# A change to a kernel

A Trainium2 kernel in raw Bass. Each change is traced through the code before it is run; then its result is given, and at the end why.

## The inputs

From the reference program:

~~~python
D_MODEL = 1024
BATCH = 1
SEQ = 512
DEPTH = 2
DEC_BATCH = 8
DEC_SEQ = 1
PAST_LEN = 4096
PAGE_SIZE = 128
N_AB = (DEPTH + 1) // 2
N_C = DEPTH // 2
EPS = 1e-6
D_A = D_MODEL // 2
CONV_W = 31
H_B = 4
D_BV = D_MODEL // 2
D_BK = D_BV // 2
DK_B = D_BK // H_B
DV_B = D_BV // H_B
GATE_RANK = 16
GATE_TAU = 16.0
GLA_CHUNK = 64
D_IN_AB = 2 * D_A + 2 * D_BK + 2 * D_BV + GATE_RANK
H_C = 16
D_NOPE = 64
D_ROPE = 32
D_V = 64
R_Q = 384
R_KV = 256
D_IN_C = R_Q + R_KV + D_ROPE
ROPE_BASE = 10000.0
MLA_SCALE = (D_NOPE + D_ROPE) ** -0.5
Q_BLOCK = 128
H_P = 8
N_KEYS = 128
N_EXPERTS = N_KEYS * N_KEYS
D_KEY = 256
D_HALF = D_KEY // 2
TOPK = 16
PEER_BLOCK = 128
kernel_name = 'hybrid_conv_gla_mla_peer_step'
~~~

The reference program's inputs, by name, type and shape:

~~~text
x_prompt: float32 [1, 512, 1024]
x_sample: float32 [8, 1, 1024]
cache_ckv: float32 [1, 320, 128, 256]
cache_kpe: float32 [1, 320, 128, 32]
state_conv: float32 [1, 8, 30, 512]
state_gla: float32 [1, 8, 4, 64, 128]
page_table: int32 [8, 32]
ab_norm: float32 [1, 1024]
ab_w_in: float32 [1, 1024, 2576]
conv_w: float32 [1, 31, 512]
conv_b: float32 [1, 512]
conv_ln_g: float32 [1, 512]
conv_ln_b: float32 [1, 512]
gla_w_gate: float32 [1, 16, 256]
gla_b_gate: float32 [1, 256]
gla_head_g: float32 [1, 128]
ab_w_out: float32 [1, 1024, 1024]
c_norm: float32 [1, 1024]
c_w_in: float32 [1, 1024, 672]
c_q_norm: float32 [1, 384]
c_kv_norm: float32 [1, 256]
c_w_q_b: float32 [1, 384, 1536]
c_w_uk: float32 [1, 256, 16, 64]
c_w_uv: float32 [1, 256, 16, 64]
c_w_out: float32 [1, 1024, 1024]
ffn_norm: float32 [2, 1024]
peer_w_q: float32 [2, 1024, 2048]
peer_keys: float32 [2, 8, 2, 128, 128]
peer_u: float32 [2, 16384, 1024]
peer_v: float32 [2, 16384, 1024]
final_norm: float32 [1024]
~~~

## The kernel

This version passes the check below. Parts that the changes do not touch are left out, as marked.

~~~python
from contextlib import ExitStack
import itertools
import numpy as np
import concourse.bass as bass
from concourse import mybir
F32 = mybir.dt.float32
I32 = mybir.dt.int32
U32 = mybir.dt.uint32
ALU = mybir.AluOpType
ACT = mybir.ActivationFunctionType
AX = mybir.AxisListType
D_MODEL, SEQ, DEC_BATCH, PAST_LEN, PAGE = 1024, 512, 8, 4096, 128
EPS = 1e-6
D_A, CONV_W, H_B, D_BV, D_BK, DK_B, DV_B, GATE_RANK = 512, 31, 4, 512, 256, 64, 128, 16
GATE_TAU = 16.0
D_IN_AB = 2 * D_A + 2 * D_BK + 2 * D_BV + GATE_RANK
H_C, D_NOPE, D_ROPE, D_V, R_Q, R_KV = 16, 64, 32, 64, 384, 256
# ... lines 18 to 20 left out
H_P, N_KEYS, D_KEY, D_HALF, TOPK = 8, 128, 256, 128, 16
N_EXPERTS = N_KEYS * N_KEYS
KC = D_MODEL // 128
# ... lines 24 to 33 left out
def bc(ap, shape):
    return ap.to_broadcast(shape)
# ... lines 36 to 40 left out
    def sem(name):
        made.append(nc.alloc_semaphore(prefix + name))
        return made[-1]
# ... lines 44 to 46 left out
K_AT, Q_AT, V_AT = 2 * D_A + D_BK, 2 * D_A, 2 * D_A + 2 * D_BK
PADDED = SEQ + 32
def even_layer(nc, w, out, ident, x_sb):
    with ExitStack() as ctx:
        def sb(name, shape, dt=F32):
            return ctx.enter_context(nc.sbuf_tensor("a_" + name, shape, dt))
        sem = signals(nc, ctx, "a_")
        w_in = sb("w_in", [128, KC, D_IN_AB])
        w_out = w_in[:, :, 0:D_MODEL]
# ... lines 56 to 67 left out
        def state(c, g, rows=slice(0, 128)):
# ... lines 69 to 85 left out
        own_row = sb("own_row", [128, DEC_BATCH])
# ... lines 87 to 119 left out
        ps = [ctx.enter_context(nc.psum_tensor(f"a_ps{i}", [128, 1024], F32)) for i in range(4)]
        half = TOK // 2
# ... lines 122 to 157 left out
        N_SMALL = 6
# ... lines 159 to 563 left out
        def _(pe):
# ... lines 565 to 629 left out
            def sample_rows():
                pe.wait_ge(gate_act, 4)
                for k in range(KC):
                    for j in range(4):
                        src = w_in[:, k, V_AT:V_AT + D_MODEL].rearrange("p (a j v) -> p j a v", a=2, j=4)[:, j]
                        last = nc.tensor.matmul(ps[3][32 * j:32 * j + 32, 0:256], xT[:, k, SEQ:PADDED], src, start=(k == 0), stop=(k == KC - 1))
                last.then_inc(smp_rows_ps, 1)
            def level(l):
# ... lines 638 to 643 left out
                for cp in range(2):
# ... lines 645 to 647 left out
                    for c in (2 * cp, 2 * cp + 1):
                        for h in range(H_B):
                            rows = slice(64 * (h % 2), 64 * (h % 2) + 64)
# ... lines 651 to 653 left out
            def turn_keys():
# ... lines 655 to 660 left out
                for h in range(H_B):
                    rows = slice(64 * (h % 2), 64 * (h % 2) + 64)
# ... lines 663 to 673 left out
            def outputs(t):
# ... lines 675 to 678 left out
                for h in range(H_B):
                    rows = slice(64 * (h % 2), 64 * (h % 2) + 64)
# ... lines 681 to 702 left out
            def sample_outer(g):
# ... lines 704 to 709 left out
                for b in range(2):
                    for h in (2 * g, 2 * g + 1):
                        at, rows = slice(32 * h, 32 * h + DEC_BATCH), slice(64 * (h % 2), 64 * (h % 2) + 64)
# ... lines 713 to 715 left out
            def sample_read():
                pe.wait_ge(skv_used, 2)
                pe.wait_ge(q_own_ready, 2)
                for b in range(DEC_BATCH):
                    for h in range(H_B):
                        rows = slice(64 * (h % 2), 64 * (h % 2) + 64)
# ... lines 722 to 830 left out
RING = 8
GROUP = 2
# ... lines 833 to 840 left out
def peer_layer(nc, w, layer, ident, x_sb, out=None):
    with ExitStack() as ctx:
        def sb(name, shape, dt=F32):
            return ctx.enter_context(nc.sbuf_tensor(f"p{layer}_{name}", shape, dt))
        def psum(name, shape):
            return ctx.enter_context(nc.psum_tensor(f"p{layer}_{name}", shape, F32))
        sem = signals(nc, ctx, f"p{layer}_")
        rows = sb("rows", [128, RING, 2 * D_MODEL])
        w_q = sb("w_q", [128, H_P, KC, D_KEY])
        keysT = sb("keysT", [128, 2 * H_P * N_KEYS])
        gain = sb("gain", [128, D_MODEL])
        eps = sb("eps", [128, 1])
        iota16 = sb("iota16", [128, TOPK])
        spread = sb("spread", [DEC_BATCH, 128])
        own_row = sb("own_row", [128, DEC_BATCH])
        low_half = sb("low_half", [128, 2])
# ... lines 857 to 897 left out
        turn = psum("turn", [128, D_MODEL])
        q_bank = psum("q_bank", [128, 512])
        s_bank = psum("s_bank", [128, 512])
# ... lines 901 to 916 left out
        SMP_SLOT = TOPK * SMP_AT
# ... lines 918 to 925 left out
        def _(sp):
# ... lines 927 to 935 left out
            if out:
# ... lines 937 to 939 left out
                for e, t in enumerate(END_ORDER):
                    sp.wait_ge(y_ready, e + 1)
                    dst = out["y_prompt"][0, 128 * t:128 * t + 128, :] if t < NT else out["y_sample"][:, 0, :]
# ... lines 943 to 945 left out
        def _(pool):
# ... lines 947 to 950 left out
            def gather(slot, at):
                if slot >= RING:
                    pool.wait_ge(rows_used, slot - RING + 1)
                nc.gpsimd.indirect_dma_start(out=rows[:, slot % RING, :], out_offset=None, in_=w[f"peer_uv{layer}"],
                                             in_offset=bass.IndirectOffsetOnAxis(ap=at, axis=0)).then_inc(rows_in[slot % RING], 16)
# ... lines 956 to 969 left out
        def _(act):
# ... lines 971 to 986 left out
            def smp_xT_out():
                act.wait_ge(smp_xT_ps, 1)
                act.wait_ge(zeroed, 2)
                src = turn[:, :].rearrange("p (k n) -> p k n", k=KC)[:, :, 0:DEC_BATCH]
# ... lines 991 to 1109 left out
        def _(dve):
# ... lines 1111 to 1240 left out
            def sample_slots():
                for g in range(H_P // GROUP):
                    slot = SMP_SLOT + GROUP * g
# ... lines 1244 to 1263 left out
            for n in range(NW):
# ... lines 1265 to 1270 left out
                for g in range(GROUPS):
                    slot = first_slot(n) + GROUP * g
# ... lines 1273 to 1313 left out
        def _(pe):
# ... lines 1315 to 1393 left out
            for n in range(NW):
# ... lines 1395 to 1401 left out
                for g in range(GROUPS):
# ... lines 1403 to 1415 left out
                    if g == 4 and n in (SMP_FIRST, SMP_SECOND):
                        transpose_q(smp_query_no(n - SMP_FIRST))
# ... lines 1418 to 1429 stand in the diff
            return ctx.enter_context(nc.sbuf_tensor("c_" + name, shape, dt))
        sem = signals(nc, ctx, "c_")
        N_IN = KC * D_IN_C
        NU = H_C * NT
        arena = sb("arena", [128, N_IN + 4 * D_MODEL])
# ... lines 1435 to 1437 left out
        w_out = arena[:, 0:KC * D_MODEL].rearrange("p (k n) -> p k n", k=KC)
# ... lines 1439 to 1442 left out
        past, carved = smp["past"], itertools.accumulate((0, H_C * SEQ, 3 * H_C * 128, 2 * NT * SEQ, NT * H_C * D_V, 4 * SEQ, 3 * SEQ, 3 * SEQ))
        kT_at, wqx_at, pT_at0, v_at, sm_at, qT_at, cqT_at, carved_end = carved
        kT = past[:, kT_at:wqx_at].rearrange("p (h n) -> p h n", h=H_C)
        w_qx = past[:, wqx_at:pT_at0].rearrange("p (k n) -> p k n", k=3)
        v = past[:, v_at:sm_at].rearrange("p (t n) -> p t n", t=NT)
        sm = past[:, sm_at:qT_at].rearrange("p (b n) -> p b n", b=4)
# ... lines 1449 to 1458 stand in the diff
        cos2 = sb("cos2", [128, NT + 1, D_ROPE])
        sin2 = sb("sin2", [128, NT + 1, D_ROPE])
        turn_q = sb("turn_q", [128, 2, SEQ])
        mask = sb("mask", [128, SEQ])
# ... lines 1463 to 1466 left out
        ckvT = latent[:, 0:2 * SEQ].rearrange("p (c n) -> p c n", c=2)
        cq = latent[:, 2 * SEQ:2 * SEQ + 2 * R_Q].rearrange("p (b n) -> p b n", b=2)
# ... lines 1469 to 1474 stand in the diff
        rot = sb("rot", [128, 2, D_ROPE])
        rot_q = sb("rot_q", [128, 2, 4, D_ROPE])
        cqT_smp = sb("cqT_smp", [128, 3, 32])
        junk = past[:, sm_at:qT_at]
        low = sb("low", [128, 4])
        sums = sb("sums", [128, 4])
        ps = [ctx.enter_context(nc.psum_tensor(f"c_ps{i}", [128, 1024], F32)) for i in range(4)]
# ... lines 1482 to 1484 left out
        small_in, norm_in, table_in, table_ready, ids_ps, ids_ready, wqx_in, wuk_in, wuv_in, wout_in = sem("small_in"), sem("norm_in"), sem("table_in"), sem("table_ready"), sem("ids_ps"), sem("ids_ready"), sem("wqx_in"), sem("wuk_in"), sem("wuv_in"), sem("wout_in")
# ... lines 1486 to 1491 left out
        s_ps, max_ready, e_ready, sum_inv, p_ready, pT_ps, pT_ready, pv_ps, o_used, y_ps, y_used = (sem(n) for n in (
            "s_ps", "max_ready", "e_ready", "sum_inv", "p_ready", "pT_ps", "pT_ready", "pv_ps", "o_used", "y_ps", "y_used"))
# ... lines 1494 to 1500 stand in the diff
            return ps[0] if t % 2 == 0 else ps[2]
        def k_at(g):
            return ps[3] if g % 2 == 0 else ps[2]
        @block.sync
        def _(sp):
# ... lines 1506 to 1517 stand in the diff
            sp.dma_start(w_qx, w["w_qx"].rearrange("(k p) n -> p k n", p=128)).then_inc(wqx_in, 16)
            for t in range(NT + 1):
# ... lines 1520 to 1528 left out
            sp.dma_start(w_out, w["c_w_out"][0].rearrange("(k p) n -> p k n", p=128)).then_inc(wout_in, 16)
            sp.wait_ge(stores[0], 32 * (NT // 2 + 1))
            sp.wait_ge(stores[1], 32 * (NT // 2))
        @block.gpsimd
        def _(pool):
# ... lines 1534 to 1540 stand in the diff
            pool.wait_ge(pT_ps, NU)
            pool.wait_ge(pv_ps, H_C // 2)
            for b in range(PAST_BUFS):
                gather_past(nc, w, smp, b)
        @block.scalar
        def _(act):
            def mean_square(t):
# ... lines 1548 to 1551 left out
                nc.scalar.activation(xs[0:n, t % 2, :], x_sb[0:n, t, :], ACT.Square, scale=D_MODEL ** -0.5, accum_out=rstd[0:n, t % 2:t % 2 + 1]).then_inc(sq_ready, 1)
                act.wait_ge(sq_ready, t + 1)
                nc.scalar.activation(rstd[0:n, t % 2:t % 2 + 1], rstd[0:n, t % 2:t % 2 + 1], ACT.Sqrt, bias=eps[0:n, :]).then_inc(root_ready, 1)
            def latent_squares(t):
# ... lines 1556 to 1560 left out
                nc.scalar.activation(junk[0:n, 512:512 + R_KV], z_at(t)[0:n, 512:512 + R_KV], ACT.Square, scale=R_KV ** -0.5, accum_out=rstd2[0:n, t % 2, 1:2]).then_inc(zsq_ready, 1)
                act.wait_ge(zsq_ready, t + 1)
                nc.scalar.activation(rstd2[0:n, t % 2, :], rstd2[0:n, t % 2, :], ACT.Sqrt, bias=eps[0:n, :]).then_inc(zroot_ready, 1)
            def latent_out(t):
                act.wait_ge(latT_ps, t + 1)
                lat, rope = ps[1][:, 512:768].rearrange("p (c n) -> p c n", c=2), ps[1][:, 768:896]
                if t == NT:
                    nc.scalar.copy(smp["ckvT"][:], lat[:, :, 0:DEC_BATCH])
                    nc.scalar.copy(smp["kpeT"][:], rope[0:32, 0:DEC_BATCH]).then_inc(rope_copied, 2)
# ... lines 1570 to 1625 left out
        def _(dve):
# ... lines 1627 to 1655 left out
            def cq_out(t):
                n = rows_of(t)
                dve.wait_ge(latT_ps, t + 1)
                dst = cqT[:, :, cols_of(t)] if t < NT else cqT_smp[:, :, 0:n]
# ... lines 1660 to 1663 left out
            def sample_rope():
# ... lines 1665 to 1667 left out
                nc.vector.tensor_tensor(rot_q[:, 0], qs[:, :, 64:96], bc(cos2[:, NT, :].unsqueeze(1), [128, 4, D_ROPE]), ALU.mult).then_inc(qp_step, 1)
                nc.vector.tensor_tensor(rot_q[:, 1], qs[:, :, 96:128], bc(sin2[:, NT, :].unsqueeze(1), [128, 4, D_ROPE]), ALU.mult).then_inc(qp_step, 1)
                dve.wait_ge(qp_step, 2)
                nc.vector.tensor_tensor(smp["qp4"][:], bc(rot_q[:, 0].unsqueeze(2), [128, 4, 4, D_ROPE]), bc(rot_q[:, 1].unsqueeze(2), [128, 4, 4, D_ROPE]), ALU.add).then_inc(qp_step, 1)
            def q_out(h):
# ... lines 1673 to 1675 left out
                nc.vector.tensor_tensor(qT[:, h % 3, :], ps[1][:, 0:512], turn_q[:, h % 2, :], ALU.mult).then_inc(q_ready, 1)
            def masked_max(i):
# ... lines 1678 to 1681 left out
                nc.vector.tensor_tensor_reduce(sm[:, i % 4, 0:keys], s_at[i % 4][:, 0:keys], mask[:, SEQ - keys:SEQ], -MLA_SCALE, 3.0e38,
                                               ALU.add, ALU.min, low[:, i % 4:i % 4 + 1]).then_inc(max_ready, 1)
# ... lines 1684 to 1687 left out
                dve.wait_ge(sum_inv, i + 1)
                nc.vector.tensor_scalar(sm[:, i % 4, 0:keys], sm[:, i % 4, 0:keys], sums[:, i % 4:i % 4 + 1], None, ALU.mult).then_inc(p_ready, 1)
            def o_out(a):
# ... lines 1691 to 1700 stand in the diff
            turn_in(1)
            dve.wait_ge(small_in, 16 * N_SMALL)
            dve.wait_ge(consts, 3)
# ... lines 1704 to 1742 left out
        def _(pe):
# ... lines 1744 to 1795 left out
            def sample_queries():
# ... lines 1797 to 1799 left out
                for part in range(2):
                    for k in range(3):
                        for j in range(4):
                            dst = qs_at[32 * j:32 * j + 32].rearrange("p (i o n) -> p i o n", i=4, o=2)[:, :, part ^ (j % 2)]
                            src = w_qx[:, k].rearrange("p (i j o n) -> p j i o n", i=4, j=4, o=2)[:, j, :, part]
# ... lines 1805 to 1835 left out
            def weighted(a):
# ... lines 1837 to 1841 left out
                for b in range(NT):
                    for odd in range(2):
                        h, at = 2 * a + odd, (P_STRIDE + 128) * b
                        last = nc.tensor.matmul(o_at[64 * odd:64 * odd + 64, 128 * b:SEQ], v[:, b, 64 * h:64 * h + 64], p_at[h % 3][:, at:at + SEQ - 128 * b],
# ... lines 1846 to 1854 stand in the diff
            turn_rows(2)
            turn_latents(0)
# ... lines 1857 to 1890 left out
            for t in range(NT):
# ... lines 1892 to 1895 left out
                for b in range(2):
                    for k in range(KC):
                        if b == 0 and t == 0 and k == KC - 1:
                            pe.wait_ge(o_used, H_C // 2)
                        last = nc.tensor.matmul(ps[t % 2][:, 512 * b:512 * b + 512], oT[:, k, cols_of(t)], w_out[:, k, 512 * b:512 * b + 512], start=(k == 0), stop=(k == KC - 1))
                last.then_inc(y_ps, 1)
def latent_sample(nc, w, ident, x_sb, smp):
    B, NQ = DEC_BATCH, 4
    BUFS, KEYS_8, PIECES = PAST_BUFS, PAST_PIECE, PAST_PIECES
# ... lines 1905 to 1911 stand in the diff
            return ctx.enter_context(nc.sbuf_tensor("d_" + name, shape, dt))
        sem = signals(nc, ctx, "d_")
# ... lines 1914 to 1936 stand in the diff
        self_pT = sb("self_pT", [128, M])
        m1 = sb("m1", [128, 2])
        mx = sb("mx", [1, M])
        nmx = sb("nmx", [1, 4, M])
        nbias = sb("nbias", [128, 1])
        sums = sb("sums", [128, 2])
# ... lines 1943 to 1948 left out
        turn = [ctx.enter_context(nc.psum_tensor(f"d_turn{i}", [128, 1024], F32)) for i in range(2)]
        s_bank = ctx.enter_context(nc.psum_tensor("d_s", [128, 2 * KEYS], F32))
        m_bank = ctx.enter_context(nc.psum_tensor("d_m", [128, 512], F32))
# ... lines 1952 to 1954 left out
        def group(j):
            return slice(M * j, M * j + M)
# ... lines 1957 to 1959 left out
        qnT_ps, qnT_ready, ql_ps, ql_ready, qp_ps, qp_ready, self_ps, self_ready = (sem(n) for n in (
            "qnT_ps", "qnT_ready", "ql_ps", "ql_ready", "qp_ps", "qp_ready", "self_ps", "self_ready"))
        turn_ps, turn_act, turn_dve, s_ps = sem("turn_ps"), sem("turn_act"), sem("turn_dve"), sem("s_ps")
        max_ready, m1_ready, m1T_ps, mx_ready, nmx_ready, bias_ps, bias_ready, e_ready, self_e_ready = (sem(n) for n in (
            "max_ready", "m1_ready", "m1T_ps", "mx_ready", "nmx_ready", "bias_ps", "bias_ready", "e_ready", "self_e_ready"))
        self_turn_ps, self_pT_ready, total_ps, total_ready, inv_ready, o_ps, o_used, fold_ps, olT_ready = (sem(n) for n in (
# ... lines 1966 to 1984 stand in the diff
            sp.dma_start(fold[:], w["fold"]).then_inc(fold_in, 16)
            sp.dma_start(fold_h[:], w["fold_h"]).then_inc(fold_in, 16)
            sp.wait_ge(ql_ps, 1)
            sp.dma_start(w_uv, w["c_w_uv"][0].rearrange("(k p) h n -> p k (h n)", p=128)).then_inc(uv_in, 16)
            sp.wait_ge(o_ps, B - 2)
            sp.dma_start(w_out, w["c_w_out"][0].rearrange("(k p) n -> p k n", p=128)).then_inc(wout_in, 16)
        @block.gpsimd
        def _(pool):
# ... lines 1993 to 1995 left out
            for b in range(BUFS, B):
                pool.wait_ge(o_ps, b - BUFS + 1)
                gather_past(nc, w, smp, b)
        @block.scalar
        def _(act):
            act.wait_ge(qnT_ps, 1)
            for odd in range(2):
                rows = slice(64 * odd, 64 * odd + 64)
                nc.scalar.copy(qnT[rows].rearrange("p (i j) b -> p i j b", j=2),
                               turn[1][rows, 512:1024].rearrange("p (i j o n) -> p o i j n", i=4, j=2, o=2)[:, odd, :, :, 0:B]).then_inc(qnT_ready, 1)
            def latent_queries_out():
                act.wait_ge(ql_ps, 1)
                for twin in range(2):
                    for odd in range(2):
                        nc.scalar.copy(qlT[:, :, :, H_C * twin:H_C * twin + H_C].rearrange("p c b (a o) -> p o c a b", o=2)[:, odd],
                                       s_bank[:, 512 * odd:512 * odd + 128].rearrange("p (c a b) -> p c a b", c=2, a=8)).then_inc(ql_ready, 1)
# ... lines 2012 to 2016 left out
            def exps(b):
# ... lines 2018 to 2024 left out
                nc.scalar.activation(sc[:], s_bank[:, :], ACT.Exp, bias=nbias[:], scale=MLA_SCALE, accum_out=sums[:, 0:1]).then_inc(e_ready, 1)
                nc.scalar.activation(self_e[:, 0:B], self_s[:, b, :], ACT.Exp, bias=nbias[:], scale=MLA_SCALE, accum_out=sums[:, 1:2]).then_inc(self_e_ready, 1)
            def weights_out(b):
                for half in range(2):
                    act.wait_ge(turn_ps, turn_count(*weights_use(b), half))
                    nc.scalar.copy(pT[:, NQ * half:NQ * half + NQ, :].rearrange("p g n -> p (g n)"), bank(1, half)).then_inc(turn_act, 1)
                act.wait_ge(self_turn_ps, b + 1)
                nc.scalar.copy(self_pT[:], self_turned[:, 0:M]).then_inc(self_pT_ready, 1)
# ... lines 2033 to 2048 left out
            for j in range(4):
                nc.scalar.copy(y_row[:, 256 * j:256 * j + 256], turn[0][32 * j:32 * j + B, 0:256]).then_inc(y_rows, 1)
        @block.vector
        def _(dve):
            dve.wait_ge(qp_ps, 1)
            src = turn[1][:, 0:512].rearrange("p (h n) -> p n h", h=H_C)[:, 0:B]
# ... lines 2055 to 2070 stand in the diff
                    nc.vector.tensor_copy(buf(g)[:, half, :], bank(0, half)).then_inc(turn_dve, 1)
            def partial_max(b):
                dve.wait_ge(s_ps, 2 * (b + 1))
                nc.vector.tensor_reduce(m1[:, 0:1], s_bank[:, :], AX.X, ALU.max).then_inc(max_ready, 1)
# ... lines 2075 to 2078 left out
            def largest(b):
# ... lines 2080 to 2084 left out
                nc.vector.tensor_scalar(nmx[:], bc(mx[:].unsqueeze(1), [1, 4, M]), -MLA_SCALE, None, ALU.mult).then_inc(nmx_ready, 1)
            def normed(b):
                dve.wait_ge(total_ps, b + 1)
                nc.vector.tensor_reduce(total[:], total_cols, AX.X, ALU.add).then_inc(total_ready, 1)
# ... lines 2089 to 2093 left out
                    dve.wait_ge(fold_ps, b)
                nc.vector.tensor_scalar(o_n[:], o_bank[:, 0:R_KV], inv[:], None, ALU.mult).then_inc(o_used, 1)
            def folded(b):
# ... lines 2097 to 2103 stand in the diff
                if b:
                    largest(b - 1)
                page_out(b, 3)
# ... lines 2107 to 2117 left out
            for n in range(2):
                dve.wait_ge(y_rows, 2 * n + 2)
                at = slice(512 * n, 512 * n + 512)
                nc.vector.tensor_tensor(x_sb[0:B, NT, at], x_sb[0:B, NT, at], y_row[:, at], ALU.add).then_inc(y_used, 1)
        @block.tensor
        def _(pe):
# ... lines 2124 to 2129 left out
            def latent_queries():
                pe.wait_ge(uk_in, 16)
                for h in range(H_C):
                    rows = slice(64 * (h % 2), 64 * (h % 2) + 64)
# ... lines 2134 to 2137 left out
            def self_scores():
                pe.wait_ge(ql_ready, 4)
                for b in range(B):
                    dst = m_bank[0:M, b:b + 1]
                    for c in range(2):
                        nc.tensor.matmul(dst, qlT[:, c, b, :], smp["ckvT"][:, c, b:b + 1], start=(c == 0), stop=False)
                    last = nc.tensor.matmul(dst, qp_self[:, b, :], smp["kpeT"][:, b:b + 1], start=False, stop=True)
# ... lines 2145 to 2183 stand in the diff
                if b:
                    pe.wait_ge(olT_ready, b)
                nc.tensor.transpose(m1_row, m1[:, 1:2], ident[:]).then_inc(m1T_ps, 1)
# ... lines 2187 to 2191 left out
            def turn_weights(b):
                pe.wait_ge(e_ready, b + 1)
                for half in range(2):
# ... lines 2195 to 2197 left out
                    last.then_inc(turn_ps, 1)
# ... lines 2199 to 2201 left out
                nc.tensor.transpose(self_turned, self_e[:], ident[:]).then_inc(self_turn_ps, 1)
            def total_sums(b):
# ... lines 2204 to 2206 left out
                nc.tensor.matmul(total_cols, fold[:], sums[:], start=True, stop=True).then_inc(total_ps, 1)
            def weighted(b):
# ... lines 2209 to 2212 left out
                for q in range(G):
                    for j in range(4):
                        slot = NQ * (4 * (q // 4) + j) + q % 4
                        nc.tensor.matmul(o_bank[group(j), 0:R_KV], pT[:, q, group(j)], latent(b, slot), start=(q == 0), stop=(q == G - 1 and j > 0))
                nc.tensor.matmul(o_bank[group(0), 0:R_KV], self_pT[:], smp_rows(b), start=False, stop=True).then_inc(o_ps, 1)
            def smp_rows(b):
                return smp["ckv"][:]
            def fold_heads(b):
                pe.wait_ge(o_used, b + 1)
                if b:
                    pe.wait_ge(olT_ready, b)
                for c in range(2):
# ... lines 2225 to 2231 stand in the diff
                turn_pages(b, 0)
                if b == 0:
                    latent_queries()
# ... lines 2235 to 2268 left out
            for h in range(H_C):
                rows = slice(64 * (h % 2), 64 * (h % 2) + 64)
# ... lines 2271 to 2275 left out
            for k in range(KC):
                for j in range(4):
                    last = nc.tensor.matmul(turn[0][32 * j:32 * j + B, 0:256], oT[:, k, :], w_out[:, k, 256 * j:256 * j + 256], start=(k == 0), stop=(k == KC - 1))
# ... lines 2279 to 2290 stand in the diff
    p = np.arange(128)
    masks = np.zeros((128, LEVELS + 1, 128), np.int32)
    for l in range(LEVELS):
# ... lines 2294 to 2299 left out
    inv = np.power(np.float32(ROPE_BASE), -np.arange(D_ROPE // 2, dtype=np.float32) / np.float32(D_ROPE // 2)).astype(np.float32)
    ang = (pos[:, :, None] * inv).astype(np.float32)
    cos, sin = np.cos(ang).astype(np.float32), np.sin(ang).astype(np.float32)
    c = np.ascontiguousarray(np.concatenate([cos, cos], axis=2)[:, 0:NT].transpose(2, 1, 0)).reshape(D_ROPE, SEQ)
    s = np.ascontiguousarray(np.concatenate([-sin, sin], axis=2)[:, 0:NT].transpose(2, 1, 0)).reshape(D_ROPE, SEQ)
    one = np.ones((D_ROPE, SEQ), np.float32)
# ... lines 2306 to 2312 stand in the diff
            "own_row32": (p[:, None] % 32 == np.arange(DEC_BATCH)[None, :]).astype(np.float32),
            "own_col32": np.tile(np.eye(DEC_BATCH, 32, dtype=np.float32)[None], (128, 1, 1)),
            "iota16": np.tile(np.arange(TOPK, dtype=np.float32), (128, 1)),
            "spread": (p[None, :] // TOPK == np.arange(DEC_BATCH)[:, None]).astype(np.float32),
# ... lines 2317 to 2323 stand in the diff
    def query_columns():
        q = a["c_w_q_b"][0].reshape(R_Q, H_C // 2, 2, D_NOPE + D_ROPE)
        nope, pe = q[..., :D_NOPE], q[..., D_NOPE:]
        turned = np.concatenate([pe[..., 16:], pe[..., :16]], axis=-1)
        even, odd = np.concatenate([nope, pe, turned], axis=-1)[:, :, 0], np.concatenate([pe, turned, nope], axis=-1)[:, :, 1]
        return np.ascontiguousarray(np.stack([even, odd], axis=2)).reshape(R_Q, H_C * 128)
    def low_rows(g):
        rows = np.zeros((4, 32, D_BK), g.dtype)
        rows[:, 32 - GATE_RANK:] = g
        return rows.reshape(128, D_BK)
    return {
# ... lines 2335 to 2338 left out
        "chan_cols": lambda: np.ascontiguousarray(np.stack([cols(a[n][0]) for n in ("conv_b", "conv_ln_g", "conv_ln_b")], axis=1)),
        "gate_b_cols": lambda: cols(a["gla_b_gate"][0]),
        "c_norm_cols": lambda: cols(a["c_norm"][0]),
        "q_norm_cols": lambda: cols(a["c_q_norm"][0]),
        "w_ukT": lambda: np.ascontiguousarray(a["c_w_uk"][0].reshape(R_KV, H_C // 2, 128).transpose(2, 1, 0)),
        "w_q_heads": lambda: np.ascontiguousarray(a["peer_w_q"].reshape(2, KC, 128, H_P, D_KEY).transpose(0, 2, 3, 1, 4)),
# ... lines 2345 to 2351 stand in the diff
def program(nc, w, out):
    with ExitStack() as ctx:
        ident = ctx.enter_context(nc.sbuf_tensor("ident", [128, 128], F32))
        x_sb = ctx.enter_context(nc.sbuf_tensor("x_sb", [128, NT + 1, D_MODEL], F32))
        even_layer(nc, w, out, ident, x_sb)
        peer_layer(nc, w, 0, ident, x_sb)
        with ExitStack() as odd:
            smp = sample_buffers(nc, odd)
# ... lines 2360 to 2366 stand in the diff
         "new_conv_prompt": (1, 1, PAD, D_A), "new_conv_sample": (1, DEC_BATCH, PAD, D_A),
         "new_gla_prompt": (1, 1, H_B, DK_B, DV_B), "new_gla_sample": (1, DEC_BATCH, H_B, DK_B, DV_B)}
# ... lines 2369 to 2373 left out
    arrays.update((k, a) for k, a in constants().items() if k in _USED)
    arrays.update((k, f()) for k, f in laid_out({n: np.asarray(a) for n, a in inputs.items()}).items() if k in _USED)
# ... lines 2376 to 2381 left out
~~~

## The check

Each version is built for the chip and then run in the instruction-level simulator with its race detector on. The run must end, and the outputs must be finite and agree with the reference within bounds. A version can fail by a data race, a semaphore race, a deadlock, NaN or inf, wrong values, a read of memory that it has not written, or a refusal by the build. The simulator fills memory that was never written with NaN and refuses most reads of bytes that still belong to an earlier tile. The race detector takes semaphore waits and drains, with what follows from them, as order. Queue order serves between TensorE's matmuls and transposes, except in the row-tile case below; on another engine it does not order a compute instruction's write after an earlier compute instruction's read, whatever the distance. It also counts as data races, when nothing orders them, two engines on one PSUM bank and 32-partition quadrant, reads included; two matmuls from different row tiles of one tiling mode into one bank and quadrant; and two Pool instructions in which different Q7 cores both read or both write the same 16 partitions, the cores being counted from each operand's start partition. A wait on an engine's compute instruction covers its earlier compute instructions. Most reads of SBUF or PSUM bytes last written under another tensor's name are refused, padding included.

## Change 1, to the kernel above

~~~diff
--- before.py
+++ after.py
@@ -1418,12 +1418,17 @@
                     if g == 6 and n == SMP_SECOND:
                         smp_scores()
 def gather_past(nc, w, smp, b):
-    at = smp["past"][:].rearrange("p (b g r) -> p b g r", b=PAST_BUFS, g=PAST_PIECES)[:, b % PAST_BUFS]
+    at = smp["past"][:].rearrange("p (b n) -> p b n", b=PAST_BUFS)[:, b % PAST_BUFS]
     for g in range(PAST_PIECES):
         piece = PAST_PIECES * b + g
-        nc.gpsimd.indirect_dma_start(out=at[:, g, :], out_offset=None, in_=w["cache_rows"],
+        nc.gpsimd.indirect_dma_start(out=at[:, LATENT * g:LATENT * g + LATENT], out_offset=None, in_=w["cache_rows"],
                                      in_offset=bass.IndirectOffsetOnAxis(ap=smp["row_ids"][:, piece:piece + 1], axis=0)
                                      ).then_inc(smp["past_in"][b % PAST_BUFS][g], 16)
+    for i in range(PAST_PIECE):
+        col, to = DEC_BATCH * PAST_PIECES + PAST_PIECE * b + i, LATENT * PAST_PIECES + 128 * i
+        nc.gpsimd.indirect_dma_start(out=at[:, to:to + 128], out_offset=None, in_=w["cache_kpeT"],
+                                     in_offset=bass.IndirectOffsetOnAxis(ap=smp["row_ids"][:, col:col + 1], axis=0)
+                                     ).then_inc(smp["rope_in"][b % PAST_BUFS], 16)
 def latent_projections(nc, w, out, ident, x_sb, smp):
     with ExitStack() as ctx:
         def sb(name, shape, dt=F32):
@@ -1449,10 +1454,10 @@
         qT = past[:, qT_at:cqT_at].rearrange("p (b n) -> p b n", b=3)
         cqT = past[:, cqT_at:carved_end].rearrange("p (c n) -> p c n", c=3)
         NB = DEC_BATCH * PAST_PIECES
-        table = sb("table", [PAST_PIECE, NB], I32)
-        table_f = sb("table_f", [PAST_PIECE, NB])
-        spread = sb("spread", [PAST_PIECE, 128])
-        part = sb("part", [128, 1])
+        NR = DEC_BATCH * PAST_PIECE
+        PIECE_AT = slice(32, 32 + PAST_PIECES)
+        table = sb("table", [32 + PAST_PIECES, NR], I32)
+        part = sb("part", [128, 2])
         norm_col = sb("norm_col", [128, KC])
         qn_col = sb("qn_col", [128, 3])
         kv_gain = sb("kv_gain", [128, R_KV])
@@ -1469,6 +1474,8 @@
         P_STRIDE = SEQ - 128
         P_ROWS = P_STRIDE * (NT - 1) + SEQ
         p_at = [past[:, pT_at0:pT_at0 + P_ROWS], past[:, pT_at0 + P_ROWS:pT_at0 + 2 * P_ROWS], latent[:, 0:P_ROWS]]
+        table_f = past[0:32 + PAST_PIECES, pT_at0 + 2 * P_ROWS:pT_at0 + 2 * P_ROWS + NR]
+        spread = past[0:32 + PAST_PIECES, pT_at0 + 2 * P_ROWS + NR:pT_at0 + 2 * P_ROWS + NR + 128]
         ckv = sb("ckv", [128, 2, R_KV])
         kz = sb("kz", [128, 2, 4, D_ROPE])
         kraw = sb("kraw", [128, D_ROPE])
@@ -1494,7 +1501,7 @@
         stores = [sem("stores_even"), sem("stores_odd")]
         w_in_in = [sem("w_in_first"), sem("w_in_second")]
         block = ctx.enter_context(nc.Block())
-        N_SMALL = 7
+        N_SMALL = 6
         def p_blocks(h, t):
             return p_at[h % 3].rearrange("p (m n) -> p m n", n=128)[:, t:t + 3 * t + 1:3, :]
         def z_at(t):
@@ -1506,12 +1513,13 @@
             half = KC // 2
             c_w_in = w["c_w_in"][0].rearrange("(k p) n -> p k n", p=128)
             sp.dma_start(w_in[:, 0:half], c_w_in[:, 0:half]).then_inc(w_in_in[0], 16)
-            for dst, name in ((table, "page_cols"), (spread, "spread"), (part, "sixteenth")):
-                sp.dma_start(dst[:], w[name]).then_inc(table_in, 16)
+            for dst, name in ((table[0:PAST_PIECE, 0:NB], "page_cols"), (table[PIECE_AT, :], "page_pieces"), (spread[0:PAST_PIECE, :], "spread"),
+                              (spread[PIECE_AT, :], "spread4"), (part[:], "part_rest")):
+                sp.dma_start(dst, w[name]).then_inc(table_in, 16)
             sp.dma_start(norm_col[:], w["c_norm_cols"]).then_inc(norm_in, 16)
             sp.dma_start(w_in[:, half:KC], c_w_in[:, half:KC]).then_inc(w_in_in[1], 16)
             sp.dma_start(kv_gain[:], w["c_kv_norm"].to_broadcast([128, R_KV])).then_inc(small_in, 16)
-            for dst, name in ((sin2, "sin2"), (cos2, "cos2"), (qn_col, "q_norm_cols"), (smp["four"], "four"), (mask, "causal"), (turn_q, "turn_q")):
+            for dst, name in ((sin2, "sin2"), (cos2, "cos2"), (qn_col, "q_norm_cols"), (mask, "causal"), (turn_q, "turn_q")):
                 sp.dma_start(dst[:], w[name]).then_inc(small_in, 16)
             sp.dma_start(w_uv, w["c_w_uv"][0].rearrange("(k p) h n -> p k (h n)", p=128)).then_inc(wuv_in, 16)
             sp.dma_start(w_uk, w["c_w_uk"][0].rearrange("(k p) h n -> p k (h n)", p=128)).then_inc(wuk_in, 16)
@@ -1534,7 +1542,7 @@
             nc.gpsimd.memset(eps[:], EPS).then_inc(consts, 1)
             nc.gpsimd.memset(cqT_smp[:], 0.0).then_inc(consts, 1)
             nc.gpsimd.memset(smp["ckv"][:], 0.0).then_inc(consts, 1)
-            pool.wait_ge(ids_ready, 1)
+            pool.wait_ge(ids_ready, 2)
             pool.wait_ge(qs_ps, 1)
             pool.wait_ge(q_ps, H_C)
             pool.wait_ge(s_ps, NU)
@@ -1691,10 +1699,12 @@
                 dve.wait_ge(pv_ps, a + 1)
                 nc.vector.tensor_copy(oT[:, a, :], o_at).then_inc(o_used, 1)
             scale_rows(0)
-            dve.wait_ge(table_in, 48)
-            nc.vector.tensor_copy(table_f[:], table[:]).then_inc(table_ready, 1)
+            dve.wait_ge(table_in, 80)
+            nc.vector.tensor_copy(table_f[0:PAST_PIECE, 0:NB], table[0:PAST_PIECE, 0:NB]).then_inc(table_ready, 1)
+            nc.vector.tensor_copy(table_f[PIECE_AT, :], table[PIECE_AT, :]).then_inc(table_ready, 1)
             dve.wait_ge(ids_ps, 1)
-            nc.vector.tensor_scalar(smp["row_ids"][:], ps[0][:, 0:NB], 128.0 / PAST_PIECE, part[:], ALU.mult, ALU.add).then_inc(ids_ready, 1)
+            nc.vector.tensor_scalar(smp["row_ids"][:, 0:NB], ps[0][:, 0:NB], 128.0 / PAST_PIECE, part[:, 0:1], ALU.mult, ALU.add).then_inc(ids_ready, 1)
+            nc.vector.tensor_scalar(smp["row_ids"][:, NB:NB + NR], ps[0][:, NB:NB + NR], float(D_ROPE), part[:, 1:2], ALU.mult, ALU.add).then_inc(ids_ready, 1)
             dve.wait_ge(norm_in, 16)
             turn_in(0)
             scale_rows(1)
@@ -1846,9 +1856,10 @@
                                                 start=(b == 0), stop=(b == NT - 1))
                 last.then_inc(pv_ps, 1)
             turn_rows(0)
-            pe.wait_ge(table_ready, 1)
-            nc.tensor.matmul(ps[0][:, 0:NB], spread[:], table_f[:], start=True, stop=True).then_inc(ids_ps, 1)
-            pe.wait_ge(ids_ready, 1)
+            pe.wait_ge(table_ready, 2)
+            nc.tensor.matmul(ps[0][:, 0:NB], spread[0:PAST_PIECE, :], table_f[0:PAST_PIECE, 0:NB], start=True, stop=True)
+            nc.tensor.matmul(ps[0][:, NB:NB + NR], spread[PIECE_AT, :], table_f[PIECE_AT, :], start=True, stop=True).then_inc(ids_ps, 1)
+            pe.wait_ge(ids_ready, 2)
             project(0)
             turn_rows(1)
             project(1)
@@ -1905,7 +1916,7 @@
     G = NP // NQ
     M = 2 * H_C
     KEYS = NQ * 128
-    TURNS = G + 2
+    TURNS = G + 1
     CKV_BUFS = 6
     with ExitStack() as ctx:
         def sb(name, shape, dt=F32):
@@ -1914,23 +1925,25 @@
         w_up = sb("w_up", [128, 2 * H_C * D_V])
         w_ukT = w_up[:, :].rearrange("p (h r) -> p h r", h=H_C // 2)
         w_uv = w_up[:, :].rearrange("p (c n) -> p c n", c=2)
-        four = smp["four"]
         fold = sb("fold", [128, 128])
         fold_h = sb("fold_h", [128, H_C])
         one = sb("one", [1, 1])
-        past, past_in = smp["past"][:].rearrange("p (b g r) -> p b g r", b=BUFS, g=PIECES), smp["past_in"]
+        past, past_in, rope_in = smp["past"][:].rearrange("p (b n) -> p b n", b=BUFS), smp["past_in"], smp["rope_in"]
         def latent(b, slot, c=None):
-            at, n = (R_KV * (slot % KEYS_8), R_KV) if c is None else (R_KV * (slot % KEYS_8) + 128 * c, 128)
-            return past[:, b % BUFS, slot // KEYS_8, at:at + n]
+            at, n = (R_KV * slot, R_KV) if c is None else (R_KV * slot + 128 * c, 128)
+            return past[:, b % BUFS, at:at + n]
+        def rope_keys(b, g):
+            piece, first = NQ * g // KEYS_8, NQ * g % KEYS_8
+            at = past[32 * piece:32 * piece + D_ROPE, b % BUFS, LATENT * PIECES:LATENT * PIECES + 128 * KEYS_8]
+            return at.rearrange("d (i s o) -> d s i o", i=KEYS_8, s=KEYS_8)[:, first:first + NQ]
         W_OUT_IN = (B - 3) % BUFS
-        w_out = past[:, W_OUT_IN].rearrange("p s r -> p (s r)")[:, 0:KC * D_MODEL].rearrange("p (k n) -> p k n", k=KC)
+        w_out = past[:, W_OUT_IN, 0:KC * D_MODEL].rearrange("p (k n) -> p k n", k=KC)
         qnT = sb("qnT", [128, H_C // 2, B])
         qlT = sb("qlT", [128, 2, B, M])
-        qpT = sb("qpT", [128, B, NQ, M])
+        qpT = sb("qpT", [128, B, M])
         qp_self = sb("qp_self", [32, B, M])
         self_s = sb("self_s", [128, B, B])
         ckvT = sb("ckvT", [128, CKV_BUFS, 2, KEYS])
-        kpeT = sb("kpeT", [128, G, 128])
         sc = sb("sc", [128, 2 * KEYS])
         self_e = sb("self_e", [128, 128])
         pT = sb("pT", [128, G, 128])
@@ -1966,19 +1979,20 @@
             "self_turn_ps", "self_pT_ready", "total_ps", "total_ready", "inv_ready", "o_ps", "o_used", "fold_ps", "olT_ready"))
         oT_ps, oT_ready, y_ps, y_rows, y_used = sem("oT_ps"), sem("oT_ready"), sem("y_ps"), sem("y_rows"), sem("y_used")
         block = ctx.enter_context(nc.Block())
-        KPE, PT = 0, 7
+        PT = 7
         GROUP_TURN = (1, 2, 3, 4, 5, 6, 8, 9)
+        ACT_TURNS, DVE_TURNS = 5, 4
         def turn_count(i, b, half):
-            return 2 * (TURNS * b + i + (b == 0 and i < PT)) - 1 + half
+            return 2 * (TURNS * b + i - 1 + (b == 0 and i < PT)) - 1 + half
         def turned(i, b, half=1):
-            n = TURNS // 2 * b + i // 2 + (b == 0 and i < PT) if i % 2 else TURNS // 2 * b + i // 2 + 1
+            n = ACT_TURNS * b + i // 2 + (b == 0 and i < PT) if i % 2 else DVE_TURNS * b + i // 2
             return (turn_act if i % 2 else turn_dve, 2 * n - 1 + half)
         def bank(i, half):
             return turn[i % 2][:, KEYS * half:KEYS * half + KEYS]
         def weights_use(b):
-            return (PT, b + 1) if b + 1 < B else (0, B)
+            return (PT, b + 1) if b + 1 < B else (1, B)
         def weights_turned(b):
-            return turned(PT, b + 1) if b + 1 < B else (turn_act, TURNS * B)
+            return turned(PT, b + 1) if b + 1 < B else (turn_act, 2 * ACT_TURNS * B)
         @block.sync
         def _(sp):
             sp.dma_start(w_ukT, w["w_ukT"]).then_inc(uk_in, 16)
@@ -2055,16 +2069,12 @@
             for twin in range(2):
                 at = slice(H_C * twin, H_C * twin + H_C)
                 nc.vector.tensor_copy(qp_self[:, :, at], src[0:32]).then_inc(qp_ready, 1)
-                nc.vector.tensor_tensor(qpT[:, :, :, at], bc(src.unsqueeze(2), [128, B, NQ, H_C]), bc(four[:].unsqueeze(1).unsqueeze(3), [128, B, NQ, H_C]), ALU.mult).then_inc(qp_ready, 1)
+                nc.vector.tensor_copy(qpT[:, :, at], src).then_inc(qp_ready, 1)
             def self_out():
                 dve.wait_ge(consts, 3)
                 dve.wait_ge(self_ps, 1)
                 nc.vector.tensor_copy(self_s[0:M].rearrange("p a b -> p (a b)")[:, 0:B * B:B + 1], m_bank[0:M, 0:B]).then_inc(self_ready, 1)
                 dve.wait_ge(self_ready, 1)
-            def rope_out(b):
-                for half in range(2):
-                    dve.wait_ge(turn_ps, turn_count(KPE, b, half))
-                    nc.vector.tensor_copy(kpeT[:, NQ * half:NQ * half + NQ, :].rearrange("p g n -> p (g n)"), bank(0, half)).then_inc(turn_dve, 1)
             def page_out(b, g):
                 for half in range(2):
                     dve.wait_ge(turn_ps, turn_count(GROUP_TURN[g], b, half))
@@ -2097,7 +2107,6 @@
                 dve.wait_ge(fold_ps, b + 1)
                 nc.vector.tensor_copy(olT[:, :, :, b], fold_out.rearrange("p (c h) -> p c h", c=2)).then_inc(olT_ready, 1)
             for b in range(B):
-                rope_out(b)
                 if b >= 2:
                     folded(b - 2)
                 page_out(b, 1)
@@ -2145,39 +2154,34 @@
                 last.then_inc(self_ps, 1)
             def turn_free(i, b, half):
                 before = i - 4 if b == 0 and i == PT + 2 else i - 2
-                if before >= 0:
+                if before >= 1:
                     pe.wait_ge(*turned(before, b, half))
                 elif b:
-                    pe.wait_ge(*turned(before + TURNS, b - 1, half))
-            def turn_rope(b):
-                for half in range(2):
-                    turn_free(KPE, b, half)
-                    for g in range(NQ * half, NQ * half + NQ):
-                        if g % 2 == 0:
-                            pe.wait_ge(past_in[b % BUFS][g // 2], 16 * (b // BUFS + 1))
-                        at = KEYS_8 * R_KV + 128 * (g % 2)
-                        last = nc.tensor.transpose(turn[0][:, 128 * g:128 * g + 128], past[:, b % BUFS, g // 2, at:at + 128], ident[:])
-                    last.then_inc(turn_ps, 1)
+                    pe.wait_ge(*turned(9 if i == 1 else 8, b - 1, half))
             def turn_pages(b, g):
                 i = GROUP_TURN[g]
                 for c in range(2):
                     turn_free(i, b, c)
+                    if c == 0 and NQ * g % KEYS_8 == 0:
+                        pe.wait_ge(past_in[b % BUFS][NQ * g // KEYS_8], 16 * (b // BUFS + 1))
                     for a in range(NQ):
                         last = nc.tensor.transpose(turn[i % 2][:, KEYS * c + 128 * a:KEYS * c + 128 * a + 128], latent(b, NQ * g + a, c), ident[:])
                     last.then_inc(turn_ps, 1)
             def scores(b, half):
                 for g in range(4 * half, 4 * half + 4):
                     pe.wait_ge(*turned(GROUP_TURN[g], b))
-                pe.wait_ge(*turned(KPE, b))
+                if half == 0:
+                    pe.wait_ge(rope_in[b % BUFS], 16 * KEYS_8 * (b // BUFS + 1))
                 if b:
                     pe.wait_ge(e_ready, b)
                 for c in range(2):
                     for j in range(4):
                         nc.tensor.matmul(s_bank[group(j), KEYS * half:KEYS * half + KEYS], qlT[:, c, b, :], buf(4 * half + j)[:, c, :], start=(c == 0), stop=False)
-                for a in range(NQ):
-                    for j in range(4):
-                        at = KEYS * half + 128 * a
-                        last = nc.tensor.matmul(s_bank[group(j), at:at + 128], qpT[:, b, a, :], kpeT[:, 4 * half + j, :], start=False, stop=(a == NQ - 1))
+                for j in range(4):
+                    g = 4 * half + j
+                    rows = slice(32 * (NQ * g // KEYS_8), 32 * (NQ * g // KEYS_8) + D_ROPE)
+                    last = nc.tensor.matmul(s_bank[group(j), KEYS * half:KEYS * half + KEYS].rearrange("p (s i o) -> p s i o", s=NQ, i=KEYS_8),
+                                            qpT[rows, b, :], rope_keys(b, g), start=False, stop=True)
                 last.then_inc(s_ps, 1)
             def turn_max(b):
                 pe.wait_ge(m1_ready, b + 1)
@@ -2225,7 +2229,6 @@
                     last = nc.tensor.matmul(fold_out[:, H_C * c:H_C * c + H_C], o_n[:, 128 * c:128 * c + 128], fold_h[:], start=True, stop=True)
                 last.then_inc(fold_ps, 1)
             for b in range(B):
-                turn_rope(b)
                 if b == 0:
                     pe.wait_ge(qnT_ready, 2)
                     pe.wait_ge(qp_ready, 4)
@@ -2279,12 +2282,14 @@
             last.then_inc(y_ps, 1)
 PAST_BUFS, PAST_PIECE, PAST_PIECES = 3, 8, NP // 8
 ROW = PAST_PIECE * (R_KV + D_ROPE)
+LATENT = PAST_PIECE * R_KV
 def sample_buffers(nc, ctx):
     def sb(name, shape, dt=F32):
         return ctx.enter_context(nc.sbuf_tensor("smp_" + name, shape, dt))
     sem = signals(nc, ctx, "smp_")
     return {"past": sb("past", [128, PAST_BUFS * PAST_PIECES * ROW]), "past_in": [[sem(f"past_in{b}_{g}") for g in range(PAST_PIECES)] for b in range(PAST_BUFS)],
-            "row_ids": sb("row_ids", [128, DEC_BATCH * PAST_PIECES], I32), "four": sb("four", [128, 4]),
+            "rope_in": [sem(f"rope_in{b}") for b in range(PAST_BUFS)],
+            "row_ids": sb("row_ids", [128, DEC_BATCH * (PAST_PIECES + PAST_PIECE)], I32),
             "ckv": sb("ckv", [128, R_KV]), "ckvT": sb("ckvT", [128, 2, DEC_BATCH]), "kpeT": sb("kpeT", [32, DEC_BATCH]),
             "qn2": sb("qn2", [128, 4, 2, D_NOPE]), "qp4": sb("qp4", [128, 4, 4, D_ROPE])}
 def constants():
@@ -2306,7 +2311,6 @@
     return {"cos2": np.concatenate([cos, cos], axis=2), "sin2": np.concatenate([-sin, sin], axis=2),
             "causal": np.concatenate([np.zeros((128, SEQ - 128)), np.where(p[None, :] <= p[:, None], 0.0, NEG_MASK)], axis=1).astype(np.float32),
             "turn_q": np.stack([np.concatenate([one, one, c, s]), np.concatenate([c, s, one, one])], axis=1),
-            "four": (p[:, None] // D_ROPE == np.arange(4)[None, :]).astype(np.float32),
             "ident": np.eye(128, dtype=np.float32),
             "fold": (p[:, None] % 32 == p[None, :] % 32).astype(np.float32),
             "fold_h": (p[:, None] % 32 == np.arange(H_C)[None, :]).astype(np.float32), "level_masks": masks,
@@ -2317,7 +2321,8 @@
             "spread8": (p[None, :] % DEC_BATCH == np.arange(DEC_BATCH)[:, None]).astype(np.float32),
             "own_row": (p[:, None] % DEC_BATCH == np.arange(DEC_BATCH)[None, :]).astype(np.float32),
             "low_half": np.stack([p % 32 < 16, p % 32 >= 16], axis=1).astype(np.float32),
-            "sixteenth": (p % TOPK).astype(np.float32)[:, None]}
+            "spread4": (p[None, :] // D_ROPE == np.arange(PAST_PIECES)[:, None]).astype(np.float32),
+            "part_rest": np.stack([p % TOPK, p % D_ROPE], axis=1).astype(np.float32)}
 def laid_out(a):
     def cols(v):
         return np.ascontiguousarray(v.reshape(-1, 128).T)
@@ -2345,7 +2350,9 @@
         "keysT": lambda: np.ascontiguousarray(a["peer_keys"].transpose(0, 4, 1, 2, 3)).reshape(2, N_KEYS, -1),
         "peer_uv0": lambda: np.concatenate([a["peer_u"][0], a["peer_v"][0]], axis=1),
         "peer_uv1": lambda: np.concatenate([a["peer_u"][1], a["peer_v"][1]], axis=1),
-        "cache_rows": lambda: np.concatenate([a["cache_ckv"][0].reshape(-1, 8 * R_KV), a["cache_kpe"][0].reshape(-1, 8 * D_ROPE)], axis=1),
+        "cache_rows": lambda: a["cache_ckv"][0].reshape(-1, 8 * R_KV),
+        "cache_kpeT": lambda: np.ascontiguousarray(a["cache_kpe"][0].reshape(-1, 16, 8, D_ROPE).transpose(0, 3, 2, 1)).reshape(-1, 128),
+        "page_pieces": lambda: np.ascontiguousarray(a["page_table"].reshape(DEC_BATCH, -1, 8).transpose(1, 0, 2)).reshape(-1, 8 * DEC_BATCH),
         "page_cols": lambda: np.ascontiguousarray(a["page_table"].reshape(-1, 8).T),
         "state_conv_cols": lambda: np.ascontiguousarray(a["state_conv"][0].reshape(DEC_BATCH, PAD, 4, 128).transpose(3, 2, 0, 1)),
     }
@@ -2360,7 +2367,7 @@
             latent_projections(nc, w, out, ident, x_sb, smp)
             latent_sample(nc, w, ident, x_sb, smp)
         peer_layer(nc, w, 1, ident, x_sb, out)
-_USED = ['ab_norm_cols', 'ab_w_in', 'ab_w_out', 'c_kv_norm', 'c_norm_cols', 'c_w_in', 'c_w_out', 'c_w_uk', 'c_w_uv', 'cache_rows', 'causal', 'chan_cols', 'conv_w_cols', 'cos2', 'ffn_norm', 'final_norm', 'fold', 'fold_h', 'four', 'gate_b_cols', 'gla_head_g', 'gate_rows', 'ident', 'iota16', 'keysT', 'level_masks', 'low_half', 'own_col32', 'own_row', 'own_row32', 'page_cols', 'peer_uv0', 'peer_uv1', 'q_norm_cols', 'sin2', 'sixteenth', 'spread', 'spread8', 'state_conv', 'state_conv_cols', 'state_gla', 'turn_q', 'w_q_heads', 'w_qx', 'w_ukT', 'x_prompt', 'x_sample']
+_USED = ['ab_norm_cols', 'ab_w_in', 'ab_w_out', 'c_kv_norm', 'c_norm_cols', 'c_w_in', 'c_w_out', 'c_w_uk', 'c_w_uv', 'cache_kpeT', 'cache_rows', 'causal', 'chan_cols', 'conv_w_cols', 'cos2', 'ffn_norm', 'final_norm', 'fold', 'fold_h', 'gate_b_cols', 'gla_head_g', 'gate_rows', 'ident', 'iota16', 'keysT', 'level_masks', 'low_half', 'own_col32', 'own_row', 'own_row32', 'page_cols', 'page_pieces', 'part_rest', 'peer_uv0', 'peer_uv1', 'q_norm_cols', 'sin2', 'spread', 'spread4', 'spread8', 'state_conv', 'state_conv_cols', 'state_gla', 'turn_q', 'w_q_heads', 'w_qx', 'w_ukT', 'x_prompt', 'x_sample']
 _OUTS = {"y_prompt": (1, SEQ, D_MODEL), "y_sample": (DEC_BATCH, 1, D_MODEL),
          "new_ckv_prompt": (1, 1, SEQ, R_KV), "new_kpe_prompt": (1, 1, SEQ, D_ROPE),
          "new_ckv_sample": (1, DEC_BATCH, 1, R_KV), "new_kpe_sample": (1, DEC_BATCH, 1, D_ROPE),
~~~

### Trace

1. Hunks in order.
- `gather_past`: `past` is viewed as `[p, b, n]`. Latent pieces land at `LATENT*g`. Eight new rope gathers use `row_ids` columns from 32 up and increment `rope_in[b % 3]`.
- `table` becomes `[36, 64]` int32, `part` becomes `[128, 2]`, and `PIECE_AT` is 32:36.
- `table_f` and `spread` become views of `past`.
- `N_SMALL` goes from 7 to 6 and the `four` load is dropped.
- SP issues five table loads on `table_in`.
- Pool waits `ids_ready` 2.
- DVE makes two casts and two `tensor_scalar` reads of `ps[0]`.
- PE issues two index matmuls into `ps[0][:, 0:32]` and `ps[0][:, 32:96]`.
- `latent_sample`: `TURNS` is G+1, `latent` and `w_out` are re-viewed, `rope_keys` is new, `qpT` shrinks and `kpeT` goes.
- `turn_count`, `turned`, `weights_use` and `weights_turned` are renumbered.
- `qpT` is a plain copy; `rope_out` and `turn_rope` are removed; `turn_free` changes and the `past_in` wait moves into `turn_pages`.
- `scores` waits on `rope_in` and issues one rope matmul per `j`.
- Host constants, layouts and `_USED` follow.

2. Numbers. NP = 4096/128 = 32, PAST_PIECES = 4, NB = 32, NR = 64, G = 8, TURNS = 9, LATENT = 2048, ROW = 2304. One buffer holds 4·2304 = 9216 elements. Latents fill 0..8192 and rope fills 8192 + 128·8 = 9216, so the layout fits exactly.

3. Do the carved views collide? `pT_at0` = 8192 + 6144 = 14336 and `v_at` = 14336 + 4096 = 18432. P_ROWS = 384·3 + 512 = 1664, so the two `p_at` views end at 17664. `table_f` covers 17664..17728 and `spread` 17728..17856, both below 18432. The bytes carry the name `smp_past` and are written by DMA or DVE before PE reads them. The later gathers come after `pool.wait_ge(ids_ready, 2)`, which follows both matmuls.

4. Load counts. Five DMAs give 80, matching `dve.wait_ge(table_in, 80)`. `kv_gain` plus five loads gives six, matching `16 * N_SMALL`. `part` and `spread` are covered through `table_in` 80, then `table_ready` 2. The casts read only the loaded regions of `table`. These counts agree.

5. The index matmuls:
`nc.tensor.matmul(ps[0][:, 0:NB], spread[0:PAST_PIECE, :], table_f[0:PAST_PIECE, 0:NB], start=True, stop=True)`
`nc.tensor.matmul(ps[0][:, NB:NB + NR], spread[PIECE_AT, :], table_f[PIECE_AT, :], start=True, stop=True).then_inc(ids_ps, 1)`
The first has operands on partitions 0..7 (K = 8), the second on partitions 32..35 (K = 4). The Trainium skill, "TensorE: Matmul & The Clock Gate", states that the row tile position comes from the partition where the operands start. The first matmul is therefore in the row tile at 0 and the second in the row tile at 32. Both have K under 32 and M = 128, so they share one tiling mode.

6. Where do they write? Columns 0..31 and 32..95 of `ps[0]` are bytes 0..383, all inside the first 2 KiB bank, on all four quadrants. Is anything placed between them? The first matmul carries no increment, and the second follows with no wait or drain. `pe.wait_ge(table_ready, 2)` precedes both and `pe.wait_ge(ids_ready, 2)` follows both. The check gives queue order between TensorE's matmuls and transposes, except across row tiles of one tiling mode in one bank and quadrant. The Trainium skill, "PSUM — Partial Sum Buffer", states that different row tiles must not access one bank at once and that software has to synchronise them; disjoint columns do not help. This is a PSUM bank conflict, present on every schedule.

7. Index values. Partition p of the rope columns holds the page for piece p//32, `i`, of sample b, since `page_pieces` column is 8b + i. The row is page·32 + p%32, and `cache_kpeT` has 32 rows per page with column o8·16 + r16 for token 8·r16 + o8. The second `start=True` clears bits only, so the first result keeps its data. Both readers are on DVE, after `ids_ps` 1. The values would be right.

8. Key order in `scores`. Latent slot 8·piece + s on partition p = 16i + o is page i, token 8o + s. After the transpose, column 128a + p of group g is (s = first + a, i, o). `rope_keys` gives `d s i o` from `(i s o)`, with element 128i + 16s + o, the same token. The output view `p s i o` with s = 4, i = 8, o = 16 spans 512 columns. The orders match.

9. Row tiles in `scores`. For half 0, g = 0..3 gives pieces 0, 0, 1, 1, so rows start at 0, 0, 32, 32. The outputs go to `group(j)`, quadrants 0..3, so different row tiles hit different quadrants. For half 1, rows start at 64, 64, 96, 96 and write the other bank of `s_bank`. The preceding K = 128 matmuls on the same quadrant use another tiling mode, which the check's bank rule does not name. `qpT[rows]` needs the rope query repeated four times over the partitions, which `qp4` supplies through the broadcast add. No second conflict of the step 6 kind appears here.

10. `rope_in`. Eight gathers of 16 give 128 per use, and the wait is 128·(b//3 + 1): 128 for b = 0, 256 for b = 3, 384 for b = 7. The gather for b = 3 waits `o_ps` 1, which PE increments after `scores(0)`, so uses do not overlap. `past_in` is waited at g = 0, 2, 4, 6 for pieces 0..3; the call order of the later `turn_pages` is left out.

11. `turn_count`. For b = 0: i = 1 gives 1, 2; i = 6 gives 11, 12; i = 8 gives 13, 14; i = 9 gives 15, 16. For b = 1: i = 1 gives 17, 18; i = 7 gives 29, 30; i = 9 gives 33, 34. For b = 7, i = 9 gives 141, 142, and the final (1, 8) gives 143, 144. The sequence has no gap.

12. `turned`. ACT at b = 0: i = 1, 3, 5, 9 give n = 1, 2, 3, 4. At b = 1: i = 1 gives 5, i = 7 gives 8, i = 9 gives 9. At b = 7, i = 9 gives 39, and the last weights turn gives n = 40, value 80 = `2 * ACT_TURNS * B`. DVE: i = 2, 4, 6, 8 give 4b + 1..4b + 4. `turn_free` sends i = 1 to (9, b−1) and i = 2 to (8, b−1), the previous users of the same bank. These are consistent.

13. Removed waits. `turn_rope` took the `past_in` waits, now restored in `turn_pages`. `rope_out` took only `turn_ps` waits. The first page write to `turn[1]` still follows `qnT_ready` 2 and `qp_ready` 4, and the two copies per twin still give 4. The body of `turn_weights` and its bank wait are left out. SBUF use in `latent_sample` falls, and growth elsewhere is a few hundred bytes.

14. Weighing. Counts, layouts and indices close. The one fault found is the unordered pair of step 6: row tiles 0 and 32 writing the first bank of `ps[0]`. It occurs early in `latent_projections`, ahead of every changed line in `latent_sample`, and does not depend on timing. The forecast is a data race reported as a PSUM bank conflict between those two matmuls.

Verdict before the run: it fails with a data race (chance of passing: 8 in 100).

### Result

The version failed with a data race.

~~~text
PsumBankConflict: PSUM bank conflict (core 0): PE WRITE(c_ps0) and the earlier PE WRITE(c_ps0) both use PSUM bank 0, partitions 0-31, and nothing orders them: the earlier instruction is PE instruction #2260 and engine PE is only synchronized with PE instructions through #2251. PSUM collision: two Tensor Engine matmuls from different row tiles (stationary operands at SBUF partitions 0 and 32, tiling mode 32x128) write the same PSUM bank quadrant (partitions 0-127 and 0-127) without ordering. The PE array runs different row tiles of one tiling mode concurrently; on trn2 this is NRT error 1004 (PSUM_COLLISION) at 4 or more fp32 columns per matmul and silently wrong sums at 1-2 columns.
Prior Instruction I-14053 :  PE Matmult wait:S[c_table_ready]>=2 out=[dt.float32@c_ps0_set:[[1024, 128], [1, 32]]] in=[dt.float32@smp_past_set+17664:[[27648, 8], [1, 32]], dt.float32@smp_past_set+17728:[[27648, 8], [1, 128]]] start_tensor_calc=True stop_tensor_calc=True tile_size=(32, 128) tile_position=(0, 0) 
Current Instruction I-14054 :  PE Matmult out=[dt.float32@c_ps0_set+32:[[1024, 128], [1, 64]]] in=[dt.float32@smp_past_set+902400:[[27648, 4], [1, 64]], dt.float32@smp_past_set+902464:[[27648, 4], [1, 128]]] start_tensor_calc=True stop_tensor_calc=True tile_size=(32, 128) tile_position=(32, 0)  update:S[c_ids_ps]++1
~~~

## Trying a fix

Step 6 found it: instructions I-14053 and I-14054, tile positions (0, 0) and (32, 0), both write bank 0 of `c_ps0`. A semaphore wait between them supplies the order and assumes nothing about the other bank's users; step 9 clears `scores`.

~~~diff
--- before.py
+++ after.py
@@ -1703,5 +1703,5 @@
             nc.vector.tensor_copy(table_f[0:PAST_PIECE, 0:NB], table[0:PAST_PIECE, 0:NB]).then_inc(table_ready, 1)
             nc.vector.tensor_copy(table_f[PIECE_AT, :], table[PIECE_AT, :]).then_inc(table_ready, 1)
-            dve.wait_ge(ids_ps, 1)
+            dve.wait_ge(ids_ps, 2)
             nc.vector.tensor_scalar(smp["row_ids"][:, 0:NB], ps[0][:, 0:NB], 128.0 / PAST_PIECE, part[:, 0:1], ALU.mult, ALU.add).then_inc(ids_ready, 1)
             nc.vector.tensor_scalar(smp["row_ids"][:, NB:NB + NR], ps[0][:, NB:NB + NR], float(D_ROPE), part[:, 1:2], ALU.mult, ALU.add).then_inc(ids_ready, 1)
@@ -1858,5 +1858,6 @@
             turn_rows(0)
             pe.wait_ge(table_ready, 2)
-            nc.tensor.matmul(ps[0][:, 0:NB], spread[0:PAST_PIECE, :], table_f[0:PAST_PIECE, 0:NB], start=True, stop=True)
+            nc.tensor.matmul(ps[0][:, 0:NB], spread[0:PAST_PIECE, :], table_f[0:PAST_PIECE, 0:NB], start=True, stop=True).then_inc(ids_ps, 1)
+            pe.wait_ge(ids_ps, 1)
             nc.tensor.matmul(ps[0][:, NB:NB + NR], spread[PIECE_AT, :], table_f[PIECE_AT, :], start=True, stop=True).then_inc(ids_ps, 1)
             pe.wait_ge(ids_ready, 2)
~~~

The second index matmul now starts only after the first has completed, so the two row tiles cannot meet in the bank. `ids_ps` reaches 2, and DVE waits for 2 before either read. The second increment follows PE's wait for 1, so it cannot race that wait. No cycle arises, because the first matmul needs nothing further. The remaining risk is a fault later in `latent_sample` that this early stop hid; the trace found none. Chance of passing: 86 in 100.

The patched version passed the check.

The run confirms that the wait orders the two index matmuls and that nothing hidden behind them fails the check; the patched version was not run on a chip. The patch cures the fault and gives up only the possible overlap of those two matmuls. Another place to mend would be the operands: with the `page_pieces` and `spread4` rows also starting at partition 0, in columns of their own, both matmuls would share a row tile.

## Why change 1 failed

The rule: matmuls from different row tiles of one tiling mode must not write one PSUM bank and quadrant unordered, and queue order does not serve between them. The check states it, and the Trainium skill, "PSUM — Partial Sum Buffer", agrees. Before the change one index matmul stood here alone, so no pair existed. A chip would be harmed too: the skill page gives error 1004 at 4 or more fp32 columns per matmul (not run on a chip).

The trace in hindsight. Steps 5 and 6 decided it, and the message names that pair. Its offsets 17664 and 17728 confirm step 3.

The trace named no second fault. The patched version keeps `scores`, `turn_count`, `turned` and the gathers, so the index values of step 7 and steps 8 to 13 hold in the simulator; that settles nothing about the chip. Step 7's remark that the second `start=True` leaves the first result's data was put to use: both outputs still share a bank, and the outputs agree with the reference.

Several steps rested on left-out lines: step 2 inferred `NP` = 32, and the first output's width of 32 bears out `NP // 8` = 4 (the width 64 does not depend on `NP`); step 9 assumed the path from `qp4` to `turn[1]`; steps 11 and 12 assumed the call order of the turns; step 13 left the body of `turn_weights` and its bank wait open.

To carry over. When a change adds a small-K matmul whose operands start at another 32-partition offset and nothing orders it against another matmul of the same tiling mode, work out the PSUM bank and quadrants of both outputs. Disjoint columns of one bank are not enough: they need different banks or quadrants, operands in one row tile, or a semaphore wait or drain between them.
